# Two-block transformer forward pass with attention and product-key experts

A Trainium2 kernel in raw Bass, and a series of changes to it. Each change is traced through the code, then its result is given.

The kernel streams 394 weight chunks through a ring of four slots. The scalar engine's `hi` rounds a chunk from `raw` into `WH`, the vector engine's `lo` leaves the remainder in `WL`, and the tensor engine multiplies both parts by split activations and raises `chunk_done`, which frees the slot. The two attention phases run as ten pipelined steps on the scalar, vector and tensor engines, part unrolled and part in a `Fori` loop, with PSUM banks 2 and 3 shared by the odd feature tiles and by `values`. The expert phase walks 128 columns of `G`: an up product, Gelu, a gate multiply, a split into `wvH` and `wvL`, and a down product. Only counted semaphores order the engines, and `up(c, g, per)` turns a step and a loop index into the count to wait for.

## The inputs

The reference program's inputs, by name, type and shape:

~~~text
x: float32 [1, 256, 1024]
a_norm_g: float32 [1, 1024]
a_w_in: float32 [1, 1024, 6144]
a_ln_g: float32 [1, 2048]
a_ln_b: float32 [1, 2048]
a_ws: float32 [1, 16, 128, 128]
a_bs: float32 [1, 16, 128]
a_w_out: float32 [1, 2048, 1024]
kv_norm_g: float32 [1024]
w_kv: float32 [1024, 256]
b_kv: float32 [256]
b_norm_g: float32 [1, 1024]
b_w_in: float32 [1, 1024, 2048]
b_bq: float32 [1, 1024]
b_sinks: float32 [1, 16]
b_w_out: float32 [1, 1024, 1024]
final_norm_g: float32 [1024]
c_2: float32 [1, 1024]
ada_w_2: float32 [1, 1024, 6144]
ada_b_2: float32 [1, 6144]
norm1_g_2: float32 [1, 1024]
w_in_2: float32 [1, 1024, 3072]
na_rpb_2: float32 [1, 8, 15, 31]
out_norm_na_g_2: float32 [1, 512]
out_norm_dil_g_2: float32 [1, 512]
w_out_2: float32 [1, 1024, 1024]
norm2_g_2: float32 [1, 1024]
peer_wq_2: float32 [1, 1024, 2048]
peer_subkeys_2: float32 [1, 2, 128, 128]
peer_u_2: float32 [1, 16384, 1024]
peer_v_2: float32 [1, 16384, 1024]
final_g_2: float32 [1024]
~~~

## The kernel

This version passes the check below. Parts that the changes do not touch are left out, as marked.

~~~python
from contextlib import ExitStack
import numpy as np
import concourse.bass as bass
from concourse import mybir
F32 = mybir.dt.float32
F32R = mybir.dt.float32r
U32 = mybir.dt.uint32
ALU = mybir.AluOpType
ACT = mybir.ActivationFunctionType
AX_X = mybir.AxisListType.X
P = 128
T = 256
NT = T // P
D = 1024
KC = D // P
CW = KC * P
AW = 2048
AG = AW // P
HD = 64
NPAIR = 8
NMOD = 6 * D // P
NK = 128
PH = 8
TOPK = 16
NEG = -1e30
EPS_A = 1e-5
EPS_B = 1e-6
RING = 4
C_V, C_UG = 0, AG
C_AOUT = C_UG + 2 * AG
C_KV = C_AOUT + 2 * KC
C_QG = C_KV + 2
C_BOUT = C_QG + 2 * NPAIR
C_V2 = C_BOUT + KC
C_QK = C_V2 + KC
C_COUT = C_QK + 2 * NPAIR
C_WQ = C_COUT + KC
C_UV = C_WQ + 2 * PH
NCHUNK = C_UV + 2 * NK
V_AG, V_KG, V_BG, V_BQ, V_BK, V_N1, V_N2 = 0, 8, 16, 24, 32, 33, 41
V_ADAB, V_OG = 49, 49 + NMOD
V_FG = V_OG + 8
NVEC = V_FG + 8
ROWS = [TOPK // (a + 1) for a in range(TOPK)]
STARTS = [sum(ROWS[:a]) for a in range(TOPK)]
NCAND = sum(ROWS)
class Chain:
    def __init__(self, eng, sem):
        self.eng, self.sem, self.n = eng, sem, 0
    def __call__(self, ins):
        self.n += 1
        ins.then_inc(self.sem, 1)
        self.eng.wait_ge(self.sem, self.n)
def up(c, g=None, per=1):
    return c if g is None else g * per + c
def tiles(view, c, g=None, per=1, width=1):
    if g is None:
        return view[:, c:c + width]
    n = view.shape[1] // per * per
    grouped = view[:, 0:n].rearrange("p (g j) n -> p g j n", j=per)
    return grouped[:, bass.ds(g + c // per, 1), c % per:c % per + width].rearrange("p a j n -> p (a j) n")
def column(view, c, g=None, per=1):
    if g is None:
        return view[:, c:c + 1]
    n = view.shape[1] // per * per
    return view[:, 0:n].rearrange("p (g j) -> p g j", j=per)[:, bass.ds(g + c // per, 1), c % per]
def two_block_kernel(nc, stream, xT, vecs, cI, cB, rows, wsT, adaT, att_bias, skT, spill, out):
    with ExitStack() as ctx:
        def sb(name, shape, dt=F32):
            return ctx.enter_context(nc.sbuf_tensor(name, shape, dt))
        def sem(name):
            return ctx.enter_context(nc.semaphore(name))
        raw = sb("raw", [P, RING, CW])
        WH = sb("WH", [P, RING, CW], F32R)
        WL = sb("WL", [P, RING, CW], F32R)
# ... lines 76 to 87 left out
        G = sb("G", [P, T, NK])
# ... lines 89 to 91 left out
        def at(name, kib, shape, dt=F32):
            off = int(kib * 1024)
            assert off + int(np.prod(shape[1:])) * 4 <= T * NK * 4, name
            return nc.alloc_sbuf_tensor_at(name, shape, dt, offset=base + off)
# ... lines 96 to 98 left out
        YH = at("YH", 24, [P, AG, T], F32R)
        YL = at("YL", 40, [P, AG, T], F32R)
        ada = at("ada", 56, [P, 2, D])
        cb = at("cb", 64, [P, D])
        V = at("V", 68, [P, NT, AW])
# ... lines 104 to 112 left out
        R = at("R", 120.5, [P, 2, T])
# ... lines 114 to 149 left out
        g2b = at("g2b", 92, [P, D])
        diags = at("diags", 100, [P, KC, P])
        zsum = at("zsum", 91.5, [P, NT * PH])
        posi = at("posi", 104, [P, NT * PH, TOPK], U32)
        xtok = at("xtok", 108, [P, NT, D])
        xt2 = at("xt2", 0, [P, NT, D])
        g2r = at("g2r", 8, [P, D])
        fgr = at("fgr", 12, [P, D])
        yo = at("yo", 16, [P, NT, D])
        sqf = at("sqf", 24, [P, NT, D])
        modT, mod = small[:, 0:NMOD], small[:, NMOD:2 * NMOD]
        s1, s2 = small[:, 96:104], small[:, 104:112]
        rtok = small[:, 112:116]
        mx, negm, dsk = small[:, 116:120], small[:, 120:124], small[:, 124:128]
        small_es = small[:, 128:136].rearrange("p (a k) -> p a k", a=2)
        small_den = small[:, 136:144].rearrange("p (a k) -> p a k", a=2)
        small_rc = small[:, 144:152].rearrange("p (a k) -> p a k", a=2)
        mv = small[:, 152:156]
        rstd, st0, st1 = small[:, 156:158], small[:, 158:160], small[:, 160:162]
        st2, fsum = small[:, 162:163], small[:, 164:166]
        ps = ctx.enter_context(nc.psum_tensor("ps", [P, 8, 512], F32))
# ... lines 171 to 194 left out
        p_ready, es_ready, den_ready, rc_ready = sem("p_ready"), sem("es_ready"), sem("den_ready"), sem("rc_ready")
        pt_mm, pt_ready, o_mm, on_ready, ot_mm, ot_done = (
            sem("pt_mm"), sem("pt_ready"), sem("o_mm"), sem("on_ready"), sem("ot_mm"), sem("ot_done"))
        g_ready, gate_ready = sem("g_ready"), sem("gate_ready")
        qt_ready, sc_mm, sc_ready, sc_used = sem("qt_ready"), sem("sc_mm"), sem("sc_ready"), sem("sc_used")
        tr_mm, tr_ready, spill_done = sem("tr_mm"), sem("tr_ready"), sem("spill_done")
        lists_ready, lt_mm, lt_ready, exp_in, exp_ready = (
            sem("lists_ready"), sem("lt_mm"), sem("lt_ready"), sem("exp_in"), sem("exp_ready"))
        hot_ready, gate_mm, gate_out = sem("hot_ready"), sem("gate_mm"), sem("gate_out")
        gelu_ready, w_ready, wh_ready, wl_ready = (
            sem("gelu_ready"), sem("w_ready"), sem("wh_ready"), sem("wl_ready"))
        fin_in, fy_ready, fsum_ready, out_ready, out_done = (
            sem("fin_in"), sem("fy_ready"), sem("fsum_ready"), sem("out_ready"), sem("out_done"))
        ada_sum, ln_r, t_ready, mxs_ready, mt_ready = (
            sem("ada_sum"), sem("ln_r"), sem("t_ready"), sem("mxs_ready"), sem("mt_ready"))
        vg_ready, mg_ready, acc_clear, diag_ready = (
            sem("vg_ready"), sem("mg_ready"), sem("acc_clear"), sem("diag_ready"))
        block = ctx.enter_context(nc.Block())
        @block.sync
        def _(sp):
# ... lines 215 to 222 left out
            def groups(c, n):
                return stream[c:c + RING * n].rearrange("(g j) p n -> j p g n", j=RING)
            def load_ada(n, g=None, group=None):
                if g is not None or n >= 2:
                    sp.wait_ge(ada_used, up(n - 1, g, 2))
                if g is None:
                    sp.dma_start(ada[:, n % 2, :], adaT[n]).then_inc(ada_in[n % 2], 16)
                else:
                    sp.dma_start(ada[:, n % 2:n % 2 + 1, :], group[n % 2][:, bass.ds(g, 1), :]).then_inc(ada_in[n % 2], 16)
            def ada_groups(n, k):
                return adaT[n:n + 2 * k].rearrange("(g j) p n -> j p g n", j=2)
            def row(lo, n):
                return rows[lo:lo + n].partition_broadcast(P)
            sp.dma_start(x[:, :, :], xT).then_inc(x_in, 16)
# ... lines 237 to 298 left out
        def _(act):
            link = Chain(act, act_link)
            def hi(c, g=None):
                slot = c % RING
                act.wait_ge(raw_in[slot], up((c // RING + 1) * 16, g, 16))
                if g is not None or c >= RING:
                    act.wait_ge(chunk_done, up(c - RING + 1, g, RING))
                act.activation(WH[:, slot, :], raw[:, slot, :], ACT.Copy).then_inc(h_done, 1)
            def root(k):
                act.wait_ge(m_ready, k + 1)
                act.activation(nt[:, :], nm[:, :], ACT.Sqrt).then_inc(root_ready, 1)
# ... lines 310 to 319 left out
            def v_step(q, g=None):
                hi(2 * q + 3, g)
                act.wait_ge(chunk_done, up(2 * q + 2, g, 4))
                act.wait_ge(rtok_ready, 1)
                for t in range(NT):
                    act.activation(tiles(V[:, t, :].rearrange("p (q n) -> p q n", n=T), q, g, 2),
                                   ps[:, q % 2 * 2 + t:q % 2 * 2 + t + 1, 0:T], ACT.Copy,
                                   scale=rtok[:, t:t + 1]).then_inc(v_out, 1)
                hi(2 * q + 4, g)
# ... lines 329 to 335 left out
            def ug_step(n, g):
                hi(19 + 2 * n, g)
                act.wait_ge(gr_ready, up(n + 1, g, 2))
                act.activation(tmp[n % 2][:, :], tmp[n % 2][:, :], ACT.Silu).then_inc(sg_ready, 1)
                hi(20 + 2 * n, g)
                act.wait_ge(yf_ready, up(n + 1, g, 2))
                act.activation(tiles(YH, n, g, 2), tmp[4 + n % 2][:, :].unsqueeze(1), ACT.Copy).then_inc(yh_ready, 1)
            with act.Fori(0, AG // 2) as g:
                for n in range(2):
                    ug_step(n, g)
            def sq_tile(k, src, ready, value, n, g, per):
                act.wait_ge(ready, up(value, g, per))
                if not (g is None and k == 0):
                    act.wait_ge(sacc_done, up(k, g, per))
                act.activation(tmp[4][:, :].unsqueeze(1), tiles(src, n, g, per), ACT.Square).then_inc(sq_ready, 1)
            def aout_step(n, g=None):
                hi(51 + 2 * n, g)
# ... lines 353 to 366 left out
            def exps(p, g, sinks):
                par = p % 2
                act.wait_ge(dsk_ready if sinks else negm_ready, up(p + 1, g, 2))
                if g is not None or p >= 1:
                    act.wait_ge(pt_mm, up(p, g, 2))
                if g is not None or p >= 2:
                    act.wait_ge(rc_ready, up(p - 1, g, 2))
                for k in range(4):
                    act.activation(pr[:, k, :], s[:, k, :], ACT.Exp, bias=negm[:, k:k + 1],
                                   accum_out=small_den[:, par, k:k + 1]).then_inc(p_ready, 1)
                if sinks:
                    act.activation(small_es[:, par, :], dsk, ACT.Exp).then_inc(es_ready, 1)
# ... lines 379 to 385 left out
            def swa_step(m, g=None):
# ... lines 387 to 390 left out
                if m < 8:
                    hi(70 + 2 * m, g)
                    act.wait_ge(gr_ready, up(AG + m + 1, g, 2))
                    act.activation(tiles(sgate, m, g, 2), gr2[:, m % 2:m % 2 + 1, :], ACT.Silu).then_inc(gate_ready, 1)
                if 1 <= m <= 8:
                    pt_out(m - 1, g)
                if m >= 2:
                    act.wait_ge(yf_ready, up(AG + m - 1, g, 2))
                    act.activation(tiles(YH, m - 2, g, 2), tmp[4 + m % 2][:, :].unsqueeze(1),
                                   ACT.Copy).then_inc(yh_ready, 1)
            def steps(eng, step):
                for m in range(4):
                    step(m)
                with eng.Fori(1, 3) as g:
                    step(2, g)
                    step(3, g)
                step(8)
                step(9)
            steps(act, swa_step)
            def bout_step(n, g):
                hi(85 + n, g)
                sq_tile(8 + n, x, x_ready, 8 + n + 1, n, g, 4)
            with act.Fori(0, 2) as g:
# ... lines 414 to 420 left out
            def x1_high(n0, g):
                for j in range(2):
                    act.wait_ge(xg_ready, up(n0 + j + 1, g, 2))
                    act.activation(tiles(X1H, j, g, 2), tmp[j][:, :].unsqueeze(1), ACT.Copy).then_inc(xh_ready, 1)
            with act.Fori(0, 4) as g:
                x1_high(3 * KC, g)
            def v2_step(q, g):
                hi(C_V2 + 2 * q + 3, g)
                act.wait_ge(chunk_done, up(C_V2 + 2 * q + 2, g, 4))
                for t in range(NT):
                    act.activation(tiles(vC[:, t, :].rearrange("p (q n) -> p q n", n=T), q, g, 2),
# ... lines 432 to 436 left out
            def mix_step(m, g=None):
                if m < 8:
                    hi(C_QK + 2 * m + 3, g)
                    act.wait_ge(chunk_done, up(C_QK + 2 * m + 1, g, 4))
                    act.wait_ge(s_mm, up(8 + m - 1, g, 2))
                    act.activation(qs[:, m % 2, :], ps[:, m % 2, 0:T], ACT.Copy).then_inc(qt_ready, 1)
# ... lines 443 to 451 left out
            for k in range(2):
                root(4 + k)
                with act.Fori(0, 2) as g:
                    for j in range(2):
                        n = 4 * k + j
                        act.wait_ge(yf_ready, up(AG + 8 + n + 1, g, 2))
                        act.activation(tiles(YH, n, g, 2), tmp[j][:, :].unsqueeze(1), ACT.Copy).then_inc(yh_ready, 1)
            def cout_step(n, g):
                hi(117 + n, g)
                sq_tile(32 + n, x, x_ready, 24 + n + 1, n, g, 4)
# ... lines 462 to 475 left out
            def wq_step(n, g=None):
                hi(125 + n, g)
                act.wait_ge(chunk_done, up(123 + n, g, 4))
                if g is not None or n >= 2:
                    act.wait_ge(sc_mm, up(n - 1, g, 4))
# ... lines 481 to 496 left out
            act.wait_ge(spill_done, 32)
            def gate_step(n, g):
                act.wait_ge(gate_mm, up(4 * n + 4, g, 8))
                act.activation(tiles(G[:, :, :].rearrange("p (q t) n -> p q (t n)", t=4), n, g, 2),
                               ps[:, n:n + 1, :], ACT.Copy).then_inc(gate_out, 1)
            with act.Fori(0, T // 8) as g:
                for n in range(2):
                    gate_step(n, g)
            def gelu(j, g=None):
                act.wait_ge(chunk_done, C_UV + 1 if j == 0 else up(C_UV + 2 * j, g, 4))
                if g is not None or j >= 2:
                    act.wait_ge(wl_ready, up(j - 1, g, 2))
                act.activation(tmp[j % 2][:, :], ps[:, j % 2, 0:T], ACT.Gelu).then_inc(gelu_ready, 1)
            def w_high(j, g=None):
                act.wait_ge(w_ready, up(j + 1, g, 2))
                if g is not None or j >= 2:
                    act.wait_ge(chunk_done, up(C_UV + 2 * j - 1, g, 4))
                act.activation(wvH[:, j % 2, :], tmp[2 + j % 2][:, :], ACT.Copy).then_inc(wh_ready, 1)
            hi(141)
            gelu(0)
            w_high(0)
            hi(142)
            hi(143)
            def column_step(j, g=None):
                gelu(j, g)
                w_high(j, g)
                hi(C_UV + 4 + 2 * j, g)
                hi(C_UV + 5 + 2 * j, g)
            column_step(1)
            column_step(2)
            with act.Fori(1, (NK - 4) // 2) as g:
                column_step(1, g)
                column_step(2, g)
            for j in (NK - 3, NK - 2, NK - 1):
                gelu(j)
                w_high(j)
                if j == NK - 3:
                    hi(142 + 2 * j)
                    hi(143 + 2 * j)
            for t in range(NT):
                act.wait_ge(fy_ready, t + 1)
                act.activation(sqf[:, t, :], yo[:, t, :], ACT.Square, accum_out=fsum[:, t:t + 1]).then_inc(fsum_ready, 1)
            act.wait_ge(ln_m, 2)
            act.activation(st1, st0, ACT.Sqrt).then_inc(ln_root, 1)
        @block.vector
        def _(dve):
            link = Chain(dve, dve_link)
            def lo(c, g=None):
                slot = c % RING
                dve.wait_ge(h_done, up(c + 1, g, RING))
                if g is not None or c >= RING:
                    dve.wait_ge(chunk_done, up(c - RING + 1, g, RING))
                dve.tensor_tensor(WL[:, slot, :], raw[:, slot, :], WH[:, slot, :].bitcast(F32),
                                  ALU.subtract).then_inc(l_done, 1)
            def ada_tile(n, g=None):
                dve.wait_ge(ada_in[n % 2], up((n // 2 + 1) * 16, g, 16))
                if g is not None or n >= 1:
                    dve.wait_ge(ada_used, up(n, g, 2))
                dve.tensor_tensor_reduce(ada[:, n % 2, :], ada[:, n % 2, :], cb[:, :], 1.0, 0.0,
                                         ALU.mult, ALU.add, st2).then_inc(ada_sum, 1)
                dve.wait_ge(ada_sum, up(n + 1, g, 2))
                dve.tensor_copy(column(modT, n, g, 2), st2).then_inc(ada_used, 1)
            def newton(y, m, t, last):
                link(dve.tensor_tensor(t, y, y, ALU.mult))
                link(dve.tensor_tensor(t, t, m, ALU.mult))
                link(dve.tensor_scalar(t, t, -0.5, 1.5, ALU.mult, ALU.add))
                dve.tensor_tensor(y, y, t, ALU.mult).then_inc(last, 1)
            def rms(k, width, eps):
                dve.wait_ge(psn_ready, k + 1)
                dve.tensor_scalar(nm[:, :], ps[:, 7, 0:T], 1.0 / width, eps, ALU.mult, ALU.add).then_inc(m_ready, 1)
                dve.wait_ge(root_ready, k + 1)
                link(dve.reciprocal(R[:, k % 2, :], nt[:, :]))
                newton(R[:, k % 2, :], nm[:, :], nt[:, :], r_ready)
                dve.wait_ge(r_ready, k + 1)
            def rms_tokens(k):
                dve.wait_ge(rt_ready, k + 1)
                dve.tensor_copy(rtok[:, 2 * k:2 * k + 2],
                                ps[:, 7, T:2 * T].rearrange("p (t c) -> p t c", c=P)[:, :, 0]).then_inc(rtok_ready, 1)
# ... lines 575 to 583 left out
                dve.tensor_tensor(X1L[:, kc, :], xg0[:, kc, :], X1H[:, kc, :].bitcast(F32),
                                  ALU.subtract).then_inc(xl_ready, 1)
            for c in range(3):
                lo(c)
            rms(0, D, EPS_A)
            dve.wait_ge(cb_ready, 1)
            def v_step(q, g=None):
                lo(2 * q + 3, g)
                ada_tile(q, g)
                if g is None and q == 0:
                    rms_tokens(0)
                lo(2 * q + 4, g)
                for t in range(NT):
                    dve.wait_ge(v_out, up(2 * q + t + 1, g, 4))
                    dve.bn_stats(tiles(vst[:, t, :, :], q, g, 2),
                                 tiles(V[:, t, :].rearrange("p (q n) -> p q n", n=T), q, g, 2)).then_inc(st_done, 1)
            for q in range(2):
                v_step(q)
            with dve.Fori(1, 4) as g:
                for q in range(2):
                    v_step(q, g)
# ... lines 605 to 612 left out
            for t in range(NT):
                dve.tensor_scalar(V[:, t, :], V[:, t, :], mv[:, 2 * t:2 * t + 1], rstd[:, t:t + 1],
                                  ALU.subtract, ALU.mult).then_inc(xhat_ready, 1)
            def y_low(n, count, src, g, per):
                dve.wait_ge(yh_ready, up(count + 1, g, per))
                dve.tensor_tensor(tiles(YL, n, g, per), src, tiles(YH, n, g, per).bitcast(F32),
                                  ALU.subtract).then_inc(yl_ready, 1)
            def ug_step(n, g):
                lo(19 + 2 * n, g)
                dve.wait_ge(chunk_done, up(18 + 2 * n, g, 4))
                dve.tensor_tensor(tmp[n % 2][:, :], ps[:, 2 + n % 2, 0:T], R[:, 0, :], ALU.mult).then_inc(gr_ready, 1)
                ada_tile(8 + n, g)
                lo(20 + 2 * n, g)
# ... lines 626 to 630 left out
                dve.tensor_tensor(tmp[4 + n % 2][:, :], ps[:, n % 2, 0:T], tmp[4 + n % 2][:, :],
                                  ALU.mult).then_inc(yf_ready, 1)
                y_low(n, n, tmp[4 + n % 2][:, :].unsqueeze(1), g, 2)
            with dve.Fori(0, AG // 2) as g:
                for n in range(2):
                    ug_step(n, g)
            def x_low(XL, XH, n, count, src, g, per, cper):
                dve.wait_ge(xh_ready, up(count + 1, g, cper))
                dve.tensor_tensor(tiles(XL, n, g, per), src, tiles(XH, n, g, per).bitcast(F32),
                                  ALU.subtract).then_inc(xl_ready, 1)
            def aout_step(n, g=None):
                lo(51 + 2 * n, g)
                lo(52 + 2 * n, g)
                dve.wait_ge(chunk_done, up(50 + 2 * n, g, 4))
                dve.tensor_tensor(tiles(x, n, g, 2), tiles(x, n, g, 2), ps[:, n % 2:n % 2 + 1, 0:T],
                                  ALU.add).then_inc(x_ready, 1)
# ... lines 647 to 653 left out
            for n in range(2):
                aout_step(n)
            with dve.Fori(1, 4) as g:
                for n in range(2):
                    aout_step(n, g)
            dve.wait_ge(ada_used, 32)
            link(dve.tensor_tensor(mod[:, 0:32], modT[:, 0:32], vec[:, V_ADAB:V_ADAB + 32], ALU.add))
            link(dve.tensor_scalar(s1, mod[:, 8:16], 1.0, None, ALU.add))
            link(dve.tensor_tensor(s1, s1, vec[:, V_N1:V_N1 + 8], ALU.mult))
            lo(67)
            rms(1, D, EPS_A)
            def rope_in(i, bank, bcol, g=None):
                dve.tensor_tensor(tmp[0][:, :], ps[:, bank, 0:T], R[:, 1, :], ALU.mult).then_inc(t_ready, 1)
                dve.wait_ge(t_ready, up(i + 1, g, 2))
                if g is not None or i >= 2:
                    dve.wait_ge(q_ready, up(i - 1, g, 2))
                dve.tensor_scalar(qb[:, i % 2, :], tmp[0][:, :], bcol, None, ALU.add).then_inc(qb_ready, 1)
            def rope_out(i, bank, g=None):
                dve.wait_ge(rope_mm, up(i + 1, g, 2))
                if g is not None or i >= 2:
                    dve.wait_ge(q_ready, up(i - 1, g, 2))
                dve.tensor_tensor(tmp[2 + i % 2][:, :], ps[:, bank, T:2 * T], sinT, ALU.mult).then_inc(rope_s, 1)
            dve.wait_ge(b_in, 48)
            dve.wait_ge(chunk_done, C_KV + 1)
            rope_in(0, 6, vec[:, V_BK:V_BK + 1])
            lo(68)
            rope_out(0, 6)
            rms_tokens(1)
            dve.wait_ge(rtok_ready, 2)
            dve.wait_ge(chunk_done, C_KV + 2)
            for t in range(NT):
                dve.scalar_tensor_tensor(out=vB[:, t, :], in0=ps[:, 5, t * P:(t + 1) * P],
                                         scalar=rtok[:, 2 + t:3 + t], in1=bvb[:, :],
                                         op0=ALU.mult, op1=ALU.add).then_inc(v_ready, 1)
            def soft_in(p, g, sinks):
# ... lines 689 to 731 left out
            def swa_step(m, g=None):
                if m < 8:
                    lo(69 + 2 * m, g)
                    dve.wait_ge(chunk_done, up(67 + 2 * m, g, 4))
                    rope_in(m + 1, m % 2, column(vec[:, V_BQ:V_BQ + 8], m, g, 2), g)
                if 1 <= m <= 8:
# ... lines 738 to 740 left out
                if m < 8:
                    ada_tile(32 + m, g)
                    lo(70 + 2 * m, g)
                    dve.wait_ge(chunk_done, up(68 + 2 * m, g, 4))
                    if g is not None or m >= 2:
                        dve.wait_ge(gate_ready, up(m - 1, g, 2))
                    dve.tensor_tensor(gr2[:, m % 2, :], ps[:, 2 + m % 2, 0:T], R[:, 1, :], ALU.mult).then_inc(gr_ready, 1)
                    rope_out(m + 1, m % 2, g)
                if 1 <= m <= 8:
                    soft_sum(m - 1, g, True)
                if m >= 2:
                    dve.wait_ge(ot_mm, up(m - 1, g, 2))
                    dve.wait_ge(gate_ready, up(m - 1, g, 2))
                    y = tmp[4 + m % 2][:, :].unsqueeze(1)
                    dve.tensor_tensor(y, ps[:, 2 + (m + 1) % 2:3 + (m + 1) % 2, T:2 * T], tiles(sgate, m - 2, g, 2),
                                      ALU.mult).then_inc(yf_ready, 1)
                    y_low(m - 2, AG + m - 2, y, g, 2)
            def steps(eng, step):
                for m in range(4):
                    step(m)
                with eng.Fori(1, 3) as g:
                    step(2, g)
                    step(3, g)
                step(8)
                step(9)
            steps(dve, swa_step)
            def bout_step(n, g):
                lo(85 + n, g)
                dve.wait_ge(chunk_done, up(C_BOUT + n + 1, g, 4))
                dve.tensor_tensor(tiles(x, n, g, 4), tiles(x, n, g, 4), ps[:, n % 2:n % 2 + 1, 0:T],
                                  ALU.add).then_inc(x_ready, 1)
# ... lines 772 to 794 left out
            def v2_step(q, g):
                lo(C_V2 + 2 * q + 3, g)
                lo(C_V2 + 2 * q + 4, g)
# ... lines 798 to 800 left out
            def mix_step(m, g=None):
# ... lines 802 to 807 left out
                if m < 8:
                    ada_tile(40 + m, g)
                    lo(C_QK + 2 * m + 4, g)
                    dve.wait_ge(chunk_done, up(C_QK + 2 * m + 2, g, 4))
                    if g is not None or m >= 2:
                        dve.wait_ge(s_mm, up(8 + m - 1, g, 2))
                    dve.tensor_copy(ks[:, m % 2, :], ps[:, 2 + m % 2, 0:T]).then_inc(k_ready, 1)
                if 1 <= m <= 8:
                    soft_sum(8 + m - 1, g, False)
                if m >= 2:
                    dve.wait_ge(ot_mm, up(8 + m - 1, g, 2))
                    dve.tensor_copy(tiles(oT, m - 2, g, 2),
                                    ps[:, 2 + (m + 1) % 2:3 + (m + 1) % 2, T:2 * T]).then_inc(ot_done, 1)
            steps(dve, mix_step)
            dve.wait_ge(ada_used, NMOD)
            link(dve.tensor_tensor(mod[:, 32:48], modT[:, 32:48], vec[:, V_ADAB + 32:V_ADAB + 48], ALU.add))
            link(dve.tensor_scalar(s2, mod[:, 32:40], 1.0, None, ALU.add))
            link(dve.tensor_tensor(s2, s2, vec[:, V_N2:V_N2 + 8], ALU.mult))
            dve.wait_ge(ot_done, NPAIR)
            for k in range(2):
                rms(4 + k, D // 2, EPS_B)
                with dve.Fori(0, 2) as g:
                    for j in range(2):
                        n = 4 * k + j
                        y = tmp[j][:, :].unsqueeze(1)
                        dve.wait_ge(yl_ready, up(AG + 8 + n - 1, g, 2))
                        dve.scalar_tensor_tensor(out=y, in0=tiles(oT, n, g, 2),
                                                 scalar=column(vec[:, V_OG:V_OG + 8], n, g, 2),
                                                 in1=R[:, k:k + 1, :],
                                                 op0=ALU.mult, op1=ALU.mult).then_inc(yf_ready, 1)
                        dve.wait_ge(yf_ready, up(AG + 8 + n + 1, g, 2))
                        y_low(n, AG + 8 + n, y, g, 2)
            def cout_step(n, g):
                lo(117 + n, g)
                dve.wait_ge(chunk_done, up(C_COUT + n + 1, g, 4))
                dve.scalar_tensor_tensor(out=tiles(x, n, g, 4), in0=ps[:, n % 2:n % 2 + 1, 0:T],
                                         scalar=column(mod[:, 16:24], n, g, 4), in1=tiles(x, n, g, 4),
                                         op0=ALU.mult, op1=ALU.add).then_inc(x_ready, 1)
# ... lines 846 to 926 left out
            with dve.Fori(1, T // 8) as g:
                for n in range(8):
                    hot_step(n, g)
            def gated(j, g=None):
                dve.wait_ge(gelu_ready, up(j + 1, g, 2))
                if g is not None or j >= 2:
                    dve.wait_ge(wl_ready, up(j - 1, g, 2))
                gj = G[:, :, j:j + 1] if g is None else \
                    G[:, :, 1:NK - 1].rearrange("p t (g j) -> p j t g", j=2)[:, j - 1, :, bass.ds(g, 1)]
                dve.tensor_tensor(tmp[2 + j % 2][:, :].unsqueeze(2), tmp[j % 2][:, :].unsqueeze(2), gj,
                                  ALU.mult).then_inc(w_ready, 1)
            def w_low(j, g=None):
                dve.wait_ge(wh_ready, up(j + 1, g, 2))
                if g is not None or j >= 2:
                    dve.wait_ge(chunk_done, up(C_UV + 2 * j - 1, g, 4))
                dve.tensor_tensor(wvL[:, j % 2, :], tmp[2 + j % 2][:, :], wvH[:, j % 2, :].bitcast(F32),
                                  ALU.subtract).then_inc(wl_ready, 1)
            dve.wait_ge(gate_out, T // 4)
            lo(141)
            gated(0)
            w_low(0)
            lo(142)
            lo(143)
            def column_step(j, g=None):
                gated(j, g)
                w_low(j, g)
                lo(C_UV + 4 + 2 * j, g)
                lo(C_UV + 5 + 2 * j, g)
            column_step(1)
            column_step(2)
            with dve.Fori(1, (NK - 4) // 2) as g:
                column_step(1, g)
                column_step(2, g)
            for j in (NK - 3, NK - 2, NK - 1):
                gated(j)
                w_low(j)
                if j == NK - 3:
                    lo(142 + 2 * j)
                    lo(143 + 2 * j)
            dve.wait_ge(fin_in, 48)
            dve.wait_ge(chunk_done, NCHUNK)
            for t in range(NT):
                for h in range(2):
                    cols = slice(h * 512, h * 512 + 512)
                    link(dve.tensor_tensor(yo[:, t, cols], ps[:, 4 + 2 * t + h, :], g2r[:, cols], ALU.mult))
                dve.tensor_tensor(yo[:, t, :], yo[:, t, :], xt2[:, t, :], ALU.add).then_inc(fy_ready, 1)
            dve.wait_ge(fsum_ready, NT)
            dve.tensor_scalar(st0, fsum, 1.0 / D, EPS_B, ALU.mult, ALU.add).then_inc(ln_m, 1)
            dve.wait_ge(ln_root, 2)
            link(dve.reciprocal(rstd, st1))
# ... lines 977 to 982 left out
        def _(pool):
            pool.wait_ge(a_in, 64)
            pool.affine_select(out=ws[:, :, :], in_=ws[:, :, :], compare_op=ALU.is_ge, fill=0.0, base=0,
                               pattern=[[0, AG], [1, P]], channel_multiplier=-1).then_inc(ws_ready, 1)
            pool.wait_ge(xhat_ready, 2)
            Vg = V[:, :, :].rearrange("p c (n d) -> p n c d", d=P)
# ... lines 989 to 1018 left out
            for n in range(14, 16):
                gate_product(n)
            pool.wait_ge(yl_ready, AG)
            pool.memset(tmp[5][:, :], 0.0).then_inc(acc_clear, 1)
            pool.wait_ge(acc_clear, 1)
            def add_square(k, acc, g=None):
                pool.wait_ge(sq_ready, up(k + 2, g, 1))
                if g is not None or k >= 1:
                    pool.wait_ge(sacc_done, up(k, g, 1))
                pool.tensor_tensor(acc, acc, tmp[4][:, :], ALU.add).then_inc(sacc_done, 1)
# ... lines 1029 to 1046 left out
            def clear(acc, n):
                pool.memset(acc, 0.0).then_inc(acc_clear, 1)
                pool.wait_ge(acc_clear, n)
# ... lines 1050 to 1069 left out
        def _(pe):
# ... lines 1071 to 1079 left out
            def weight(W, slot, n=1):
                if n == 1:
                    return lambda kc: W[:, slot, kc * P:(kc + 1) * P]
                return lambda kc: W[:, slot:slot + n, kc * P:(kc + 1) * P]
            def acts(X, k0=0):
                return lambda kc: X[:, k0 + kc, :]
            def feature_tile(c, g, bank, XH, XL, k0=0, first=True, last=True):
                pe.wait_ge(l_done, up(c + 1, g, RING))
                mm = product(ps[:, bank, 0:T], (weight(WH, c % RING), weight(WL, c % RING)),
                             (acts(XH, k0), acts(XL, k0)), first=first, last=last)
                mm.then_inc(chunk_done, 1)
# ... lines 1091 to 1093 left out
                    def x_tile(X):
                        return lambda kc: X[:, kc, t * P:(t + 1) * P]
# ... lines 1096 to 1101 left out
            def spread(k, ready, count, acc):
                pe.wait_ge(ready, count)
                pe.matmul(ps[:, 7, 0:T], ones[:, :], acc, start=True, stop=True).then_inc(psn_ready, 1)
            def turn_rms(k):
                pe.wait_ge(r_ready, k + 1)
                for t in range(NT):
                    mm = pe.transpose(ps[:, 7, T + t * P:T + (t + 1) * P], R[:, k % 2, t * P:(t + 1) * P], ident)
                mm.then_inc(rt_ready, 1)
# ... lines 1110 to 1134 left out
            with pe.Fori(1, AG // 2) as g:
                for n in range(2):
                    ug_step(n, g)
            pe.wait_ge(yl_ready, AG)
            def aout_step(n, g=None):
                if g is not None or n >= 2:
                    pe.wait_ge(x_ready, up(n - 1, g, 2))
                feature_tile(C_AOUT + 2 * n, g, n % 2, YH, YL, 0, True, False)
                feature_tile(C_AOUT + 2 * n + 1, g, n % 2, YH, YL, KC, False, True)
# ... lines 1144 to 1153 left out
            def rope_turn(i, bank, g=None):
                pe.wait_ge(qb_ready, up(i + 1, g, 2))
                pe.matmul(ps[:, bank, T:2 * T], perm, qb[:, i % 2, :], start=True, stop=True).then_inc(rope_mm, 1)
            def scores(p, g, kslot):
                for h in range(2):
                    hs = slice(h * HD, (h + 1) * HD)
                    for t in range(NT):
                        mm = pe.matmul(ps[:, 4 + h, t * T:(t + 1) * T], qs[hs, p % 2, t * P:(t + 1) * P],
                                       ks[hs, kslot, :], start=True, stop=True)
                mm.then_inc(s_mm, 1)
# ... lines 1164 to 1174 left out
            def values(p, g, v_of):
                pe.wait_ge(pt_ready, up(2 * p + 2, g, 4))
                for t in range(NT):
                    for h in range(2):
                        for kt in range(NT):
                            mm = pe.matmul(ps[:, 2 + (p + 1) % 2, T + t * P + h * HD:T + t * P + (h + 1) * HD],
                                           pT[:, h, kt * NT + t, :], v_of(kt, h),
                                           start=(kt == 0), stop=(kt == NT - 1))
                mm.then_inc(o_mm, 1)
            def turn_out(p, g):
                pe.wait_ge(on_ready, up(p + 1, g, 2))
                for t in range(NT):
                    mm = pe.transpose(ps[:, 2 + (p + 1) % 2, T + t * P:T + (t + 1) * P], on[:, t, :], ident)
                mm.then_inc(ot_mm, 1)
# ... lines 1189 to 1191 left out
            def swa_step(m, g=None):
                if m < 8:
                    if g is not None or m >= 2:
                        pe.wait_ge(rope_s, up(m, g, 2))
                    feature_tile(C_QG + 2 * m, g, m % 2, X2H, X2L)
                if 1 <= m <= 8:
                    pe.wait_ge(q_ready, up(m + 1, g, 2))
                    if g is not None or m >= 2:
                        pe.wait_ge(s_ready, up(m - 1, g, 2))
                    scores(m - 1, g, 0)
                if m >= 2:
                    pe.wait_ge(gr_ready, up(AG + min(m, 8), g, 2))
                    if m == 9:
                        pe.wait_ge(yf_ready, AG + 6)
                    values(m - 2, g, lambda kt, h: vB[:, kt, h * HD:(h + 1) * HD])
                if m < 8:
                    if g is not None or m >= 3:
                        pe.wait_ge(yf_ready, up(AG + m - 2, g, 2))
                    feature_tile(C_QG + 2 * m + 1, g, 2 + m % 2, X2H, X2L)
                    rope_turn(m + 1, m % 2, g)
                if 1 <= m <= 8:
                    turn_probs(m - 1, g)
                if m >= 2:
                    turn_out(m - 2, g)
            def steps(eng, step):
                for m in range(4):
                    step(m)
                with eng.Fori(1, 3) as g:
                    step(2, g)
                    step(3, g)
                step(8)
                step(9)
            steps(pe, swa_step)
            def out_steps(c, count, x0):
                pe.wait_ge(yl_ready, count)
                with pe.Fori(0, 2) as g:
                    for n in range(4):
                        pe.wait_ge(x_ready, up(x0 + n - 1, g, 4))
                        feature_tile(c + n, g, n % 2, YH, YL)
# ... lines 1231 to 1239 left out
            def mix_step(m, g=None):
                if m < 8:
                    pe.wait_ge(v_out, 24) if g is None and m < 2 else pe.wait_ge(qt_ready, up(m - 1, g, 2))
                    feature_tile(C_QK + 2 * m, g, m % 2, X1H, X1L)
                if 1 <= m <= 8:
                    p = m - 1
                    pe.wait_ge(qt_ready, up(p + 1, g, 2))
                    pe.wait_ge(k_ready, up(p + 1, g, 2))
                    pe.wait_ge(s_ready, up(8 + p, g, 2))
                    scores(8 + p, g, p % 2)
                if m >= 2:
                    p = m - 2
                    pe.wait_ge(k_ready, up(min(m, 8), g, 2))
                    if m == 9:
                        pe.wait_ge(ot_done, 6)
                    def v_of(kt, h):
                        v = tiles(vCv[:, kt], p, g, 2)[:, :, h * HD:(h + 1) * HD]
                        return v.rearrange("p a n -> p (a n)")
                    values(8 + p, g, v_of)
                if m < 8:
                    if g is not None or m >= 3:
                        pe.wait_ge(ot_done, up(m - 2, g, 2))
                    feature_tile(C_QK + 2 * m + 1, g, 2 + m % 2, X1H, X1L)
                if 1 <= m <= 8:
# ... lines 1264 to 1308 left out
            def gate_step(n, g=None):
                if n % 4 == 0 and (g is not None or n >= 8):
                    pe.wait_ge(gate_out, up(n // 4 - 1, g, 2))
                pe.wait_ge(hot_ready, up(n + 1, g, 8))
                k = n % 4
                pe.matmul(ps[:, n // 4, k * P:(k + 1) * P], O1[:, k, :], O2[:, k, :],
                          start=True, stop=True).then_inc(gate_mm, 1)
# ... lines 1316 to 1320 left out
            def down(j, c, g=None, first=False, last=False):
                pe.wait_ge(l_done, up(c + 1, g, RING))
                pe.wait_ge(wl_ready, up(j + 1, g, 2))
                slot = c % RING
                for t in range(NT):
                    ts_ = slice(t * P, (t + 1) * P)
                    for h in range(2):
                        hs = slice(h * 512, (h + 1) * 512)
                        for i, (a, b) in enumerate(((wvH, WH), (wvH, WL), (wvL, WH))):
                            mm = pe.matmul(ps[:, 4 + 2 * t + h, :], a[:, j % 2, ts_], b[:, slot, hs],
                                           start=(first and i == 0), stop=(last and i == 2),
                                           skip_group_check=True)
                mm.then_inc(chunk_done, 1)
            def up_tile(j, c, g=None):
                if g is not None or j >= 2:
                    pe.wait_ge(gelu_ready, up(j - 1, g, 2))
                feature_tile(c, g, j % 2, X1H, X1L)
            pe.wait_ge(gate_out, T // 4)
# ... lines 1339 to 1347 left out
def _constants():
    ident = np.eye(P, dtype=np.float32)
    iota = np.tile(np.arange(P, dtype=np.float32), (P, 1))
# ... lines 1351 to 1360 left out
    cosT, sinT = np.cos(ang).astype(np.float32).T[f], np.sin(ang).astype(np.float32).T[f]
    q, k = np.arange(T)[:, None], np.arange(T)[None, :]
    window = np.where((k <= q) & (k > q - 128), 0.0, NEG).astype(np.float32)
    mask = window.reshape(NT, P, T).transpose(1, 0, 2).reshape(P, NT * T)
    d = np.abs(q - k)
    count = np.zeros((T, T))
    for span, step in ((128, 1), (512, 4), (2048, 16)):
        count += (d % step == 0) & (d <= span // 2)
    slopes = 2.0 ** (-8.0 * (np.arange(8) + 1) / 8)
    logc = np.where(count > 0, np.log(np.maximum(count, 1)), NEG)
    dil = (-slopes[:, None, None] * d[None] + logc[None]).astype(np.float32)
    return np.concatenate([ident, iota], 1), np.concatenate([perm, cosT, sinT, mask], 1), dil
def _window_index():
    grid, wr, wc = 64, 4, 16
    t = np.arange(T)
    r, c = t // grid, t % grid
    c0 = np.clip(c - wc // 2, 0, grid - wc)
    dr = r[None, :] - r[:, None] + 7
    dc = c[None, :] - c[:, None] + 15
    near = (c[None, :] >= c0[:, None]) & (c[None, :] < c0[:, None] + wc)
    assert T // grid == wr
    return dr, np.clip(dc, 0, 30), near
def kernel(**inputs):
# ... lines 1384 to 1387 left out
    def tiles_of(w):
        k, n = w.shape
        return w.reshape(k // D, KC, P, n // P, P).transpose(3, 0, 2, 1, 4).reshape(-1, P, CW)
    def weave(x, y):
        return np.stack([x, y], 1).reshape(-1, P, CW)
# ... lines 1393 to 1406 left out
    def cols(x):
        return x.reshape(-1, P).T
# ... lines 1409 to 1429 left out
    aps = [nc.dram_tensor(k, x.shape, F32, kind="ExternalInput").ap() for k, x in arrays.items()]
    spill = nc.dram_tensor("spill", [P, 3 * D], F32, kind="Internal").ap()
    out = nc.dram_tensor("out", [T, D], F32, kind="ExternalOutput").ap()
# ... lines 1433 to 1436 left out
~~~

## The check

Each version is built for the chip and then run in the instruction-level simulator with its race detector on. The run must end, and the outputs must be finite and agree with the reference within bounds. A version can fail by a data race (a PSUM bank conflict among them), a semaphore race, a deadlock, NaN or inf, wrong values, a read of memory that it has not written, or a refusal by the build. The simulator fills memory that was never written with NaN and refuses most reads of bytes that still belong to an earlier tile.

## Change 1, to the kernel above

~~~diff
--- before.py
+++ after.py
@@ -517,16 +517,13 @@
             w_high(0)
             hi(142)
             hi(143)
-            def column_step(j, g=None):
-                gelu(j, g)
-                w_high(j, g)
-                hi(C_UV + 4 + 2 * j, g)
-                hi(C_UV + 5 + 2 * j, g)
-            column_step(1)
-            column_step(2)
-            with act.Fori(1, (NK - 4) // 2) as g:
-                column_step(1, g)
-                column_step(2, g)
+            with act.Fori(0, (NK - 4) // 2) as g:
+                for i in range(2):
+                    j = 1 + i
+                    gelu(j, g)
+                    w_high(j, g)
+                    hi(142 + 2 * j, g)
+                    hi(143 + 2 * j, g)
             for j in (NK - 3, NK - 2, NK - 1):
                 gelu(j)
                 w_high(j)
~~~

The scalar engine's first two `column_step` calls are folded into its loop, which now starts at zero and names weight chunks by `142 + 2 * j`. Two things are to be checked: whether `hi` still visits every chunk once and in stream order across the loop's edges, and whether the waits on `wl_ready` and `chunk_done` in `gelu` and `w_high` are correct on the pass with `g` at zero.

`C_UV` is 138, so `C_UV + 4 + 2 * j` and `142 + 2 * j` are the same number. Before the loop stand `hi(141)`, `hi(142)` and `hi(143)`. On the pass with `g` at 0, j = 1 gives chunks 144 and 145, and j = 2 gives 146 and 147. `up` adds `RING`, or 4, for each further pass, and the slot `c % RING` does not move. The loop has (128 - 4) // 2 = 62 passes, so it ends at j = 124 with chunks 390 and 391. The tail's `j == NK - 3` takes 392 and 393, the last of 394. Each chunk is visited once, in order.

In `gelu`, j = 1 with `g` at 0 awaits `chunk_done` 140, and the guard now adds `wl_ready` 0, true from the start; j = 2 awaits 142 and `wl_ready` 1, the unrolled counts. In `w_high`, j = 1 now awaits `chunk_done` 139, which `gelu(1)` has already passed with 140, and j = 2 awaits 141 as its unrolled form did. No wait asks for more than the column needs.

Verdict: it passes the check.

Result: the version passed the check.

## Change 2, to the kernel above

~~~diff
--- before.py
+++ after.py
@@ -947,16 +947,13 @@
             w_low(0)
             lo(142)
             lo(143)
-            def column_step(j, g=None):
-                gated(j, g)
-                w_low(j, g)
-                lo(C_UV + 4 + 2 * j, g)
-                lo(C_UV + 5 + 2 * j, g)
-            column_step(1)
-            column_step(2)
-            with dve.Fori(1, (NK - 4) // 2) as g:
-                column_step(1, g)
-                column_step(2, g)
+            with dve.Fori(0, (NK - 4) // 2) as g:
+                for i in range(2):
+                    j = 1 + i
+                    gated(j, g)
+                    w_low(j, g)
+                    lo(142 + 2 * j, g)
+                    lo(143 + 2 * j, g)
             for j in (NK - 3, NK - 2, NK - 1):
                 gated(j)
                 w_low(j)
~~~

The vector engine's first two `column_step` calls are folded into its loop, which now starts at zero and names weight chunks by `142 + 2 * j`. Two things are to be checked: whether the view of `G` in `gated` selects columns 1 and 2 when `g` is zero, and whether `lo` and `w_low` wait for the right `h_done` and `chunk_done` counts on that pass.

With `g` set, `gated` takes `G[:, :, 1:NK - 1]`, columns 1 to 126, and splits it into 63 pairs; `[:, j - 1, :, bass.ds(g, 1)]` is column 1 + 2g + (j - 1), or 2g + j. With `g` at 0, j = 1 is column 1 and j = 2 is column 2. The last of 62 passes, `g` at 61, reads 123 and 124. `gated(0)` stands before the loop and 125 to 127 behind it, so all 128 columns are read once. The sliced shape is one element wide, like `G[:, :, j:j + 1]`.

`lo(144)` on the zero pass awaits `h_done` 145 and `chunk_done` 141, the counts of its unrolled form, since `C_UV + 4 + 2 * j` is `142 + 2 * j`. `w_low` at j = 1 awaits `wh_ready` 2 and now also `chunk_done` 139. `gelu(0)` awaited that same 139 before it raised `gelu_ready`, and `gated(0)` awaited `gelu_ready`, so the count is already there. `gated` at j = 1 adds only `wl_ready` 0. At j = 2 the counts are `wl_ready` 1 and `chunk_done` 141, as unrolled. The first pass therefore does the same work under sufficient waits.

Verdict: it passes the check.

Result: the version passed the check.

## Change 3, on top of change 1

~~~diff
--- before.py
+++ after.py
@@ -156,7 +156,7 @@
         g2r = at("g2r", 8, [P, D])
         fgr = at("fgr", 12, [P, D])
         yo = at("yo", 16, [P, NT, D])
-        sqf = at("sqf", 24, [P, NT, D])
+        sqf = at("sqf", 24, [P, D])
         modT, mod = small[:, 0:NMOD], small[:, NMOD:2 * NMOD]
         s1, s2 = small[:, 96:104], small[:, 104:112]
         rtok = small[:, 112:116]
@@ -201,8 +201,8 @@
         lists_ready, lt_mm, lt_ready, exp_in, exp_ready = (
             sem("lists_ready"), sem("lt_mm"), sem("lt_ready"), sem("exp_in"), sem("exp_ready"))
         hot_ready, gate_mm, gate_out = sem("hot_ready"), sem("gate_mm"), sem("gate_out")
-        gelu_ready, w_ready, wh_ready, wl_ready = (
-            sem("gelu_ready"), sem("w_ready"), sem("wh_ready"), sem("wl_ready"))
+        a_mm, gelu_ready, w_ready, wh_ready, wl_ready, y_mm = (
+            sem("a_mm"), sem("gelu_ready"), sem("w_ready"), sem("wh_ready"), sem("wl_ready"), sem("y_mm"))
         fin_in, fy_ready, fsum_ready, out_ready, out_done = (
             sem("fin_in"), sem("fy_ready"), sem("fsum_ready"), sem("out_ready"), sem("out_done"))
         ada_sum, ln_r, t_ready, mxs_ready, mt_ready = (
@@ -399,9 +399,9 @@
                     act.activation(tiles(YH, m - 2, g, 2), tmp[4 + m % 2][:, :].unsqueeze(1),
                                    ACT.Copy).then_inc(yh_ready, 1)
             def steps(eng, step):
-                for m in range(4):
-                    step(m)
-                with eng.Fori(1, 3) as g:
+                step(0)
+                step(1)
+                with eng.Fori(0, 3) as g:
                     step(2, g)
                     step(3, g)
                 step(8)
@@ -503,14 +503,14 @@
                 for n in range(2):
                     gate_step(n, g)
             def gelu(j, g=None):
-                act.wait_ge(chunk_done, C_UV + 1 if j == 0 else up(C_UV + 2 * j, g, 4))
+                act.wait_ge(a_mm, up(j + 1, g, 2))
                 if g is not None or j >= 2:
                     act.wait_ge(wl_ready, up(j - 1, g, 2))
                 act.activation(tmp[j % 2][:, :], ps[:, j % 2, 0:T], ACT.Gelu).then_inc(gelu_ready, 1)
             def w_high(j, g=None):
                 act.wait_ge(w_ready, up(j + 1, g, 2))
                 if g is not None or j >= 2:
-                    act.wait_ge(chunk_done, up(C_UV + 2 * j - 1, g, 4))
+                    act.wait_ge(y_mm, up(j - 1, g, 2))
                 act.activation(wvH[:, j % 2, :], tmp[2 + j % 2][:, :], ACT.Copy).then_inc(wh_ready, 1)
             hi(141)
             gelu(0)
@@ -532,7 +532,7 @@
                     hi(143 + 2 * j)
             for t in range(NT):
                 act.wait_ge(fy_ready, t + 1)
-                act.activation(sqf[:, t, :], yo[:, t, :], ACT.Square, accum_out=fsum[:, t:t + 1]).then_inc(fsum_ready, 1)
+                act.activation(sqf[:, :], yo[:, t, :], ACT.Square, accum_out=fsum[:, t:t + 1]).then_inc(fsum_ready, 1)
             act.wait_ge(ln_m, 2)
             act.activation(st1, st0, ACT.Sqrt).then_inc(ln_root, 1)
         @block.vector
@@ -753,9 +753,9 @@
                                       ALU.mult).then_inc(yf_ready, 1)
                     y_low(m - 2, AG + m - 2, y, g, 2)
             def steps(eng, step):
-                for m in range(4):
-                    step(m)
-                with eng.Fori(1, 3) as g:
+                step(0)
+                step(1)
+                with eng.Fori(0, 3) as g:
                     step(2, g)
                     step(3, g)
                 step(8)
@@ -935,7 +935,7 @@
             def w_low(j, g=None):
                 dve.wait_ge(wh_ready, up(j + 1, g, 2))
                 if g is not None or j >= 2:
-                    dve.wait_ge(chunk_done, up(C_UV + 2 * j - 1, g, 4))
+                    dve.wait_ge(y_mm, up(j - 1, g, 2))
                 dve.tensor_tensor(wvL[:, j % 2, :], tmp[2 + j % 2][:, :], wvH[:, j % 2, :].bitcast(F32),
                                   ALU.subtract).then_inc(wl_ready, 1)
             dve.wait_ge(gate_out, T // 4)
@@ -944,16 +944,13 @@
             w_low(0)
             lo(142)
             lo(143)
-            def column_step(j, g=None):
-                gated(j, g)
-                w_low(j, g)
-                lo(C_UV + 4 + 2 * j, g)
-                lo(C_UV + 5 + 2 * j, g)
-            column_step(1)
-            column_step(2)
-            with dve.Fori(1, (NK - 4) // 2) as g:
-                column_step(1, g)
-                column_step(2, g)
+            with dve.Fori(0, (NK - 4) // 2) as g:
+                for i in range(2):
+                    j = 1 + i
+                    gated(j, g)
+                    w_low(j, g)
+                    lo(142 + 2 * j, g)
+                    lo(143 + 2 * j, g)
             for j in (NK - 3, NK - 2, NK - 1):
                 gated(j)
                 w_low(j)
@@ -961,7 +958,7 @@
                     lo(142 + 2 * j)
                     lo(143 + 2 * j)
             dve.wait_ge(fin_in, 48)
-            dve.wait_ge(chunk_done, NCHUNK)
+            dve.wait_ge(y_mm, NK)
             for t in range(NT):
                 for h in range(2):
                     cols = slice(h * 512, h * 512 + 512)
@@ -1211,9 +1208,9 @@
                 if m >= 2:
                     turn_out(m - 2, g)
             def steps(eng, step):
-                for m in range(4):
-                    step(m)
-                with eng.Fori(1, 3) as g:
+                step(0)
+                step(1)
+                with eng.Fori(0, 3) as g:
                     step(2, g)
                     step(3, g)
                 step(8)
@@ -1364,7 +1361,8 @@
     for span, step in ((128, 1), (512, 4), (2048, 16)):
         count += (d % step == 0) & (d <= span // 2)
     slopes = 2.0 ** (-8.0 * (np.arange(8) + 1) / 8)
-    logc = np.where(count > 0, np.log(np.maximum(count, 1)), NEG)
+    with np.errstate(divide="ignore"):
+        logc = np.where(count > 0, np.log(np.maximum(count, 1)), NEG)
     dil = (-slopes[:, None, None] * d[None] + logc[None]).astype(np.float32)
     return np.concatenate([ident, iota], 1), np.concatenate([perm, cosT, sinT, mask], 1), dil
 def _window_index():
~~~

The expert phase's waits move from `chunk_done` to the new `a_mm` and `y_mm`, `sqf` shrinks to one shared tile, and several loops start at zero. Two things are to be checked: whether PE raises `a_mm` and `y_mm` to every count that `gelu`, `w_high`, `w_low` and the final vector stage await, and whether the two writes of `sqf` may share one buffer.

The names `a_mm` and `y_mm` are new here, so every use of them is in this diff. It adds `act.wait_ge(a_mm, up(j + 1, g, 2))`, waits on `y_mm` in `w_high` and `w_low`, and `dve.wait_ge(y_mm, NK)`. No `then_inc` names either semaphore; `feature_tile` and `down` still end in `mm.then_inc(chunk_done, 1)`. Both counts stay 0.

`gelu(0)` needs `a_mm` 1, so the scalar engine stops there and `gelu_ready` stays 0. DVE's `gated(0)` needs `gelu_ready` 1, so it never reaches `w_low(0)`, and `wl_ready` stays 0. PE's `down` for column 0 needs `wl_ready` 1. All three engines wait, and nothing left to run can raise `a_mm`: a deadlock.

The shared `sqf` is a second risk. Both `ACT.Square` instructions write the same [P, D] tile, and only `fy_ready` 2, raised by DVE, stands between them. The Trainium skill's ScalarE page says back-to-back ACTIVATEs overlap, and no awaited count shows that the first write has ended before the second starts. No printed line reads `sqf`, so a chip's result would not suffer. That code lies behind the column loop and is never reached.

Verdict: it deadlocks.

Result: the version deadlocked.

~~~text
DeadlockException: Deadlock detected!
simulate(): machine quiescent with 33 timeline(s) still parked — deadlock:
  core 0 I-1586: parked on SemWait { wait: SyncWait { sync_type: semaphore, id: 192, ant_name: Some("a_mm"), wait_mode: sem_ge_imm, wait_value: Some(1), wait_reg: None }, receive_overhead_ns: 8 }
  core 0 I-1588: parked on DeviceAcquire { device: Engine { engine: Activation, component: WAIT_STAGE }, role: OTHER, parts: DeviceParts { mask: 65535, mode: 0 } }
  core 0 I-1590: parked on DeviceAcquire { device: Engine { engine: Activation, component: WAIT_STAGE }, role: OTHER, parts: DeviceParts { mask: 65535, mode: 0 } }
  core 0 I-4168: parked on SemWait { wait: SyncWait { sync_type: semaphore, id: 193, ant_name: Some("gelu_ready"), wait_mode: sem_ge_imm, wait_value: Some(1), wait_reg: None }, receive_overhead_ns: 7 }
[cut]
~~~

## Change 4, on top of change 1

~~~diff
--- before.py
+++ after.py
@@ -399,9 +399,9 @@
                     act.activation(tiles(YH, m - 2, g, 2), tmp[4 + m % 2][:, :].unsqueeze(1),
                                    ACT.Copy).then_inc(yh_ready, 1)
             def steps(eng, step):
-                for m in range(4):
-                    step(m)
-                with eng.Fori(1, 3) as g:
+                step(0)
+                step(1)
+                with eng.Fori(0, 3) as g:
                     step(2, g)
                     step(3, g)
                 step(8)
@@ -753,9 +753,9 @@
                                       ALU.mult).then_inc(yf_ready, 1)
                     y_low(m - 2, AG + m - 2, y, g, 2)
             def steps(eng, step):
-                for m in range(4):
-                    step(m)
-                with eng.Fori(1, 3) as g:
+                step(0)
+                step(1)
+                with eng.Fori(0, 3) as g:
                     step(2, g)
                     step(3, g)
                 step(8)
@@ -944,16 +944,13 @@
             w_low(0)
             lo(142)
             lo(143)
-            def column_step(j, g=None):
-                gated(j, g)
-                w_low(j, g)
-                lo(C_UV + 4 + 2 * j, g)
-                lo(C_UV + 5 + 2 * j, g)
-            column_step(1)
-            column_step(2)
-            with dve.Fori(1, (NK - 4) // 2) as g:
-                column_step(1, g)
-                column_step(2, g)
+            with dve.Fori(0, (NK - 4) // 2) as g:
+                for i in range(2):
+                    j = 1 + i
+                    gated(j, g)
+                    w_low(j, g)
+                    lo(142 + 2 * j, g)
+                    lo(143 + 2 * j, g)
             for j in (NK - 3, NK - 2, NK - 1):
                 gated(j)
                 w_low(j)
@@ -1211,9 +1208,9 @@
                 if m >= 2:
                     turn_out(m - 2, g)
             def steps(eng, step):
-                for m in range(4):
-                    step(m)
-                with eng.Fori(1, 3) as g:
+                step(0)
+                step(1)
+                with eng.Fori(0, 3) as g:
                     step(2, g)
                     step(3, g)
                 step(8)
@@ -1364,7 +1361,8 @@
     for span, step in ((128, 1), (512, 4), (2048, 16)):
         count += (d % step == 0) & (d <= span // 2)
     slopes = 2.0 ** (-8.0 * (np.arange(8) + 1) / 8)
-    logc = np.where(count > 0, np.log(np.maximum(count, 1)), NEG)
+    with np.errstate(divide="ignore"):
+        logc = np.where(count > 0, np.log(np.maximum(count, 1)), NEG)
     dil = (-slopes[:, None, None] * d[None] + logc[None]).astype(np.float32)
     return np.concatenate([ident, iota], 1), np.concatenate([perm, cosT, sinT, mask], 1), dil
 def _window_index():
~~~

The attention `steps` on three engines and the vector engine's column loop now start at zero in place of unrolled first steps, and a NumPy warning is silenced. Two things are to be checked: whether the guards taken when `g` is not None ask for correct counts in `swa_step` and `mix_step` at `g` zero, and whether `gated` reads the right column of `G` on its first pass.

With `g` at 0, `up(c, 0, per)` is c, so a looped step 2 or 3 asks for the counts its unrolled form asked for; only guards that were false for it add a wait. On PE at m = 2, `g is not None or m >= 3` now takes `yf_ready` 16 in `swa_step`. The `ug_step` loop raised it 16 times before PE passed `pe.wait_ge(yl_ready, AG)`. In `mix_step` the same guard takes `ot_done` 0. In `exps`, `g is not None or p >= 2` makes a looped pair 1 await `rc_ready` 0. Guards at `m >= 2` already held. `Fori(0, 3)` covers steps 2 to 7, and `tiles(sgate, m, g, 2)` at m = 2 picks group 1, element 0, which is tile 2.

`gated` splits columns 1 to 126 of `G` into pairs, so group 0 holds columns 1 and 2 for j = 1 and j = 2. The 62 passes end at column 124, and 125 to 127 follow unrolled. At j = 1 it awaits `gelu_ready` 2 and `wl_ready` 0, and `w_low` adds `chunk_done` 139, which `gelu(0)` awaited before `gated(0)` could run. `np.errstate` changes no value, and `np.maximum(count, 1)` is never below 1. Every first pass reads and waits correctly.

Verdict: it passes the check.

Result: the version passed the check.

## Change 5, on top of change 4

~~~diff
--- before.py
+++ after.py
@@ -587,9 +587,9 @@
             def v_step(q, g=None):
                 lo(2 * q + 3, g)
                 ada_tile(q, g)
+                lo(2 * q + 4, g)
                 if g is None and q == 0:
                     rms_tokens(0)
-                lo(2 * q + 4, g)
                 for t in range(NT):
                     dve.wait_ge(v_out, up(2 * q + t + 1, g, 4))
                     dve.bn_stats(tiles(vst[:, t, :, :], q, g, 2),
@@ -657,7 +657,6 @@
             link(dve.tensor_tensor(mod[:, 0:32], modT[:, 0:32], vec[:, V_ADAB:V_ADAB + 32], ALU.add))
             link(dve.tensor_scalar(s1, mod[:, 8:16], 1.0, None, ALU.add))
             link(dve.tensor_tensor(s1, s1, vec[:, V_N1:V_N1 + 8], ALU.mult))
-            lo(67)
             rms(1, D, EPS_A)
             def rope_in(i, bank, bcol, g=None):
                 dve.tensor_tensor(tmp[0][:, :], ps[:, bank, 0:T], R[:, 1, :], ALU.mult).then_inc(t_ready, 1)
@@ -673,7 +672,6 @@
             dve.wait_ge(b_in, 48)
             dve.wait_ge(chunk_done, C_KV + 1)
             rope_in(0, 6, vec[:, V_BK:V_BK + 1])
-            lo(68)
             rope_out(0, 6)
             rms_tokens(1)
             dve.wait_ge(rtok_ready, 2)
~~~

On the vector engine, `lo(2 * q + 4, g)` moves ahead of `rms_tokens(0)`, and the calls `lo(67)` and `lo(68)` are removed. Two things are to be checked: whether `lo(4)` can obtain its `h_done` count before `rms_tokens(0)` raises `rtok_ready`, and whether `WL` and `l_done` still receive chunks 67 and 68 before `feature_tile` consumes them.

DVE's `lo(4)` begins with `dve.wait_ge(h_done, up(c + 1, g, RING))`, a count of 5, and `hi(4)` is the call that raises it to 5. On the scalar engine `v_step(0)` issues `hi(3)`, which makes the count 4, then awaits `chunk_done` 2 and `rtok_ready` 1, evacuates the two tiles, and only then calls `hi(4)`. `rtok_ready` gets its first increment from `rms_tokens(0)`, which DVE now reaches behind `lo(4)`. So DVE holds at `h_done` 4 of 5, the scalar engine holds at `rtok_ready` 0 of 1, and each needs an instruction that stands behind the other's wait. The run cannot end.

The removed calls are a second fault. The last `lo` of the `aout_step` loop is `lo(66)`, which makes `l_done` 67, and the next call is now `lo(69)`. Its increment makes 68, the count that `feature_tile` awaits for chunk 67, yet it wrote slot 1 of `WL`. Slot 3, which chunk 67 uses, still holds the low part of chunk 63, and slot 0 likewise misses chunk 68. `v_step(0)` comes long before those chunks, so the deadlock is met first.

Verdict: it deadlocks.

Result: the version deadlocked.

~~~text
DeadlockException: Deadlock detected!
simulate(): machine quiescent with 11 timeline(s) still parked — deadlock:
  Core 0: DVE waits for ACT, ACT waits for DVE.
  The program has branches, so an instruction said to be still to come may never run.
  Core 0: DVE is stuck at I-1739 (EventSemaphore, just before kernel.py:546): h_done (Sem104) is 4 and must be >= 5. ACT I-479 (Activation, kernel.py:306) would add 1, but comes 3 instructions after I-475, where ACT is stuck; 65 more instructions would add to it.
  Core 0: ACT is stuck at I-475 (Activation, kernel.py:325): rtok_ready (Sem125) is 0 and must be >= 1. DVE I-1742 (TensorCopy, kernel.py:570) would add 1, but comes 2 instructions after I-1739, where DVE is stuck; 1 more instruction would add to it.
[cut]
~~~

## Change 6, to the kernel above

~~~diff
--- before.py
+++ after.py
@@ -201,8 +201,8 @@
         lists_ready, lt_mm, lt_ready, exp_in, exp_ready = (
             sem("lists_ready"), sem("lt_mm"), sem("lt_ready"), sem("exp_in"), sem("exp_ready"))
         hot_ready, gate_mm, gate_out = sem("hot_ready"), sem("gate_mm"), sem("gate_out")
-        gelu_ready, w_ready, wh_ready, wl_ready = (
-            sem("gelu_ready"), sem("w_ready"), sem("wh_ready"), sem("wl_ready"))
+        a_mm, gelu_ready, w_ready, wh_ready, wl_ready, y_mm = (
+            sem("a_mm"), sem("gelu_ready"), sem("w_ready"), sem("wh_ready"), sem("wl_ready"), sem("y_mm"))
         fin_in, fy_ready, fsum_ready, out_ready, out_done = (
             sem("fin_in"), sem("fy_ready"), sem("fsum_ready"), sem("out_ready"), sem("out_done"))
         ada_sum, ln_r, t_ready, mxs_ready, mt_ready = (
@@ -399,9 +399,9 @@
                     act.activation(tiles(YH, m - 2, g, 2), tmp[4 + m % 2][:, :].unsqueeze(1),
                                    ACT.Copy).then_inc(yh_ready, 1)
             def steps(eng, step):
-                for m in range(4):
-                    step(m)
-                with eng.Fori(1, 3) as g:
+                step(0)
+                step(1)
+                with eng.Fori(0, 3) as g:
                     step(2, g)
                     step(3, g)
                 step(8)
~~~

Two semaphores, `a_mm` and `y_mm`, are declared, and the scalar engine's `steps` runs steps 2 and 3 as the first pass of its loop. Two things are to be checked: whether the scalar engine's waits and tile indices at `g` zero match the steps that DVE and PE still unroll, and whether the two added semaphores can be allocated without any instruction depending on them.

The scalar engine's looped step 2 has `g` at 0, where `up(c, 0, per)` is c. It awaits `gr_ready` 19, which DVE's unrolled step 2 raises as 16 + 2 + 1, and `yf_ready` 17, raised later in that same DVE step. `hi(74)` awaits `chunk_done` 71 and 19 loads of slot 2, the counts it had unrolled. `tiles(sgate, m, g, 2)` picks group 0 + 1, element 0, tile 2; `tiles(YH, m - 2, g, 2)` picks tile 0. In `mix_step`, `s_mm` 9 at m = 2 is eight `scores` of the first attention phase and one of the second. The guard `g is not None or p >= 2` in `exps` makes a looped pair 1 await `rc_ready` 0, true from the start. Three passes cover steps 2 to 7. Counts carry no trace of loops, so DVE and PE may stay unrolled.

`a_mm` and `y_mm` occur only in their declaration: no `wait_ge` and no `then_inc` names them, so no engine can stop on them. The printed `sem` declarations grow from 45 to 47, against the 256 on the core, of which some are reserved.

Verdict: it passes the check.

Result: the version passed the check.
